# A change to a kernel

A Trainium2 kernel in raw Bass. Each change is traced through the code before it is run; then its result is given, and at the end why.

## The inputs

From the reference program:

~~~python
D_MODEL = 1024
BATCH = 1
SEQ = 256
DEPTH = 2
GLA_HEADS = 4
GLA_DK = 64
GLA_DV = 128
GLA_RANK = 16
GLA_TAU = 16.0
GLA_CHUNK = 64
DIFF_HEADS = 4
DIFF_DH = 64
DIFF_DV = 2 * DIFF_DH
Q_BLOCK = 128
A_QK = GLA_HEADS * GLA_DK
A_V = GLA_HEADS * GLA_DV
B_QK = DIFF_HEADS * 2 * DIFF_DH
B_V = DIFF_HEADS * DIFF_DV
EVEN_IN = 2 * A_QK + 2 * A_V + GLA_RANK + 2 * B_QK + B_V
EVEN_MIX = A_V + B_V
DIL_PATTERNS = ((128, 1), (512, 4), (2048, 16))
DIL_GROUPS = 3
DIL_HEADS = 4
DIL_DH = 128
ODD_IN = DIL_GROUPS * 3 * DIL_HEADS * DIL_DH
ODD_MIX = DIL_HEADS * DIL_DH
D_FF = 2816
CONV_W = 3
EPS = 1e-6
N_EVEN = (DEPTH + 1) // 2
N_ODD = DEPTH // 2
POOL_WINDOWS = (2, 4, 8, 16)
N_POOL_GROUPS = len(POOL_WINDOWS)
POOL_GROUP_DIM = D_MODEL // 8
POOL_DIM = N_POOL_GROUPS * POOL_GROUP_DIM
N_HEADS = D_MODEL // 128
QK_NOPE = 64
QK_ROPE = 32
V_DIM = 64
Q_LORA = 384
KV_LORA = 256
ROPE_THETA = 10000.0
ATTN_DIM = N_HEADS * V_DIM
D_FF_2 = 4 * D_MODEL
N_MOD = 6
def setup_inputs(seed=0):
    out = dict(first_inputs(seed))
    for name, value in second_inputs(seed + 1).items():
        if name != "x":
            out[name + "_2"] = value
    return out
def setup_inputs(seed=0):
    import zlib
    import numpy as np
    out = dict(_drawn_inputs(seed))
    spreads = {}
    factors = {'norm_ffn': 3.012,
     'ev_b_a': 3.027,
     'ev_gla_gain': 6.297,
     'ev_dq_gain': 4.661,
     'ev_dk_gain': 5.014,
     'ev_lq1': 6.112,
     'ev_lk1': 8.0,
     'ev_diff_gain': 4.82,
     'od_q_gain': 8.0,
     'od_k_gain': 8.0,
     'ffn_conv_b': 6.172,
     'ln1_g_2': 8.0,
     'ln2_g_2': 6.445,
     'b_ada_2': 3.816,
     'q_norm_g_2': 8.0,
     'w_uq_2': 2.796,
     'kv_norm_g_2': 8.0,
     'w_uk_2': 3.297,
     'pool_scale_2': 8.0,
     'final_g_2': 7.891,
     'ev_lq2': 5.002,
     'ev_lk2': 8.0}
    for name, (base, spread) in spreads.items():
        noise = np.random.default_rng([zlib.crc32(name.encode()), seed]).standard_normal(out[name].shape)
        drawn = base * np.exp(spread * noise) if base else spread * noise
        out[name] = __import__('jax').numpy.asarray(drawn.astype(out[name].dtype))
    for name, factor in factors.items():
        out[name] = (out[name] * factor).astype(out[name].dtype)
    return out
~~~

## The kernel

This version passes the check below. Parts that the changes do not touch are left out, as marked.

~~~python
import itertools
from contextlib import ExitStack
import numpy as np
import concourse.bass as bass
from concourse import mybir
P = 128
TOK = 256
D = 1024
KB = D // P
FF1, FF2 = 2816, 4096
EPS = 1e-6
F32 = mybir.dt.float32
F32R = mybir.dt.float32r
I32 = mybir.dt.int32
U32 = mybir.dt.uint32
ALU = mybir.AluOpType
ACT = mybir.ActivationFunctionType
AX = mybir.AxisListType
RAW, SPLIT, RELU = 3, 3, 3
EARLY, TOP_WORDS = 28, 22448
CHUNK = 2048
NEG = -1e30
EXP_LN, EXP_TANH = "natural_log_exp_and_others", "exp_and_others"
TWO_PI_PARTS = (6.28125, 0.0019302368164062500, 0.0000050703630862)
HALVES = ["evo3", "odo3"] + [f"{tag}_3_{i}" for tag, n in (("down0", 3), ("down1", 3), ("fb0", 4), ("fb1", 4))
                             for i in range(n)] + ["wo0_3", "wo1_3"]
def linear_chunks():
    c = []
    def add(name, src, rows, cols, first=True, last=True, tm=False, diag=False, op="O"):
        ncols = len(cols)
        nb = max(1, ncols // 256) if not diag else 2
        halves = name in HALVES
        apart = halves or ncols == 160
        c.append(dict(name=name, src=src, rows=list(rows), cols=cols, first=first, last=last, tm=tm,
                      diag=diag, op=op, banks=2 if apart else nb, apart=apart, halves=halves and last,
                      width=ncols * (1 if diag else len(rows))))
    def cols(a, n):
        return list(range(a, a + n))
    k8 = range(8)
    o = {"aq": 0, "ak": 256, "av": 512, "ag": 1024, "ar": 1536, "bq": 1552, "bk": 2064, "bv": 2576}
    w = ("ev_w_in", 0)
    for name, base, tm in (("bq0", o["bq"], 0), ("ar", o["ar"], 0), ("bk0", o["bk"], 0), ("bv0", o["bv"], 1), ("bq1", o["bq"] + 256, 0),
                           ("bk1", o["bk"] + 256, 0), ("aq", o["aq"], 0), ("ak", o["ak"], 0), ("av0", o["av"], 1),
                           ("av1", o["av"] + 256, 1), ("bv1", o["bv"] + 256, 1), ("ag0", o["ag"], 0),
                           ("ag1", o["ag"] + 256, 0)):
        add(name, w, k8, cols(base, 16 if name == "ar" else 256), tm=bool(tm))
    def out_proj(tag, src, op="O"):
        for p in range(4):
            add(f"{tag}{p}", src, k8, cols(256 * p, 256), op=op)
    def conv_ffn(l):
        for j in range(11):
            add(f"up{l}g{j}", ("ffn_w_up", l), k8, cols(256 * j, 256))
            add(f"up{l}v{j}", ("ffn_w_up", l), k8, cols(FF1 + 256 * j, 256))
        for p in range(4):
            for i, r in enumerate((range(0, 8), range(8, 16), range(16, 22))):
                add(f"down{l}_{p}_{i}", ("ffn_w_down", l), r, cols(256 * p, 256), i == 0, i == 2, op="A")
    out_proj("evo", ("ev_w_out", 0), "M")
    conv_ffn(0)
    for kinds in ((0, 1), (2,)):
        for hp in range(2):
            for g in range(3):
                for s in kinds:
                    add(f"od{hp}{g}{s}", ("od_w_in", 0), k8, cols(g * 1536 + s * 512 + hp * 256, 256), tm=s == 2)
    for p in range(4):
        add(f"odo{p}", ("od_w_out", 0), range(4), cols(256 * p, 256), op="D")
    conv_ffn(1)
    nope = [h * 96 + i for h in range(8) for i in range(64)]
    rope = [h * 96 + 64 + i for h in range(8) for i in range(32)]
    for l in range(2):
        w = ("w_in_2", l)
        add(f"cq{l}a", w, k8, cols(512, 256))
        add(f"cq{l}b", w, k8, cols(768, 128) + cols(1152, 32))
        add(f"ckv{l}", w, k8, cols(896, 256))
        add(f"u{l}0", w, k8, cols(0, 256))
        add(f"uqr{l}", ("w_uq_2", l), range(3), rope, op="Q")
        add(f"uqn{l}", ("w_uq_2", l), range(3), nope, op="Q")
        add(f"u{l}1", w, k8, cols(256, 256))
# ... lines 78 to 108 left out
NB, SB0, SB1, TB, OB = 3, 4, 5, 6, 7
# ... lines 110 to 145 left out
def columns():
# ... lines 147 to 151 left out
    for name, n in (("ones", 128), ("eps", 1), ("ident", 128), ("ones64", 128), ("gla_mask", 128), ("causal", 256),
# ... lines 153 to 160 left out
def build(nc, xT, stream, ada, cond, consts_d, params_d, positions, out):
    CH, _ = linear_chunks()
# ... lines 163 to 166 left out
    with ctx:
# ... lines 168 to 173 left out
        def col(name, a=0, n=None):
            kind, at, size = where[name]
            t = consts if kind == "consts" else params
            return t[:, at + a:at + a + (size - a if n is None else n)]
# ... lines 178 to 192 left out
        rn = sb("rn", [P, TOK])
# ... lines 194 to 231 left out
        crow = sb("crow", [P, D], F32, top)
        top.close()
        adaln = ExitStack()
        adaw = [sb(f"adaw{i}", [P, 2, D], F32, adaln) for i in range(3)]
# ... lines 236 to 283 left out
        adax = [f(f"adax{i}", [P, 2, D]) for i in range(2)]
        ffn2.close()
        ps = [ctx.enter_context(nc.psum_tensor(f"bank{i}", [P, 2, TOK], F32)) for i in range(8)]
        raw_in = [sem(f"raw_in{i}") for i in range(RAW)]
        names = """ones_in gains_in consts_in params_in late_in x_in0 x_in1 pos_in high_ready low_ready products_done
            trig_angle trig_done lam_sums lam_exp lam_done dve_chain act_chain pool_chain
            half_done x_half x_updated square_half squares_ready squares_added first_high act_shifted sumsq_ready rstd_ready normed operand_high operand_low
# ... lines 291 to 301 left out
        S = {n: sem(n) for n in names}
# ... lines 303 to 311 left out
        MLA_OUT = (OB, NB)
        BEHIND_NORM = ("bq0", "up0g0", "od000", "up1g0", "cq0a", "fa0_0", "cq1a", "fa1_0")
        def gain_and_shift(i):
            if i < 4:
                return col("norm_mix" if i % 2 == 0 else "norm_ffn", 8 * (i // 2), 8), None
# ... lines 317 to 339 left out
        def projection(names, i, after=None):
# ... lines 341 to 558 left out
        def _(sp):
# ... lines 560 to 562 left out
            sp.dma_start(consts[:, 0:129], consts_d[:, 0:129]).then_inc(S["ones_in"], 16)
            sp.dma_start(params[:, 0:32], params_d[:, 0:32]).then_inc(S["gains_in"], 16)
            for ch in CH:
                n, w = ch["n"], ch["width"]
                if n == RAW:
# ... lines 568 to 571 left out
                    sp.dma_start(posi[:], positions.to_broadcast([P, TOK])).then_inc(S["pos_in"], 16)
# ... lines 573 to 578 left out
            sp.wait_ge(S["normed"], 36)
# ... lines 580 to 582 left out
        def _(pe):
# ... lines 584 to 591 left out
            def operand_wait(name):
                if name == "bq0":
                    return S["operand_low"], lambda k: FILLS["n0"] + k // 2 + 1
                if name == "evo0":
                    return S["operand_low"], lambda k: FILLS["mix0"] + MIX_ORDER.index(k) // 2 + 1
                if name in ("up0g0", "up1g0"):
                    return S["operand_low"], lambda k: FILLS["n1" if name[2] == "0" else "n3"] + k // 2 + 1
                if name == "od000":
                    return S["operand_low"], lambda k: FILLS["n2"] + k // 2 + 1
                if name == "odo0":
                    return S["operand_low"], lambda k: FILLS["mix1"] + k // 2 + 1
                if name.startswith("down") and name.split("_")[1] == "0":
                    l = int(name[4])
                    return S["act_low"], lambda k: 11 * l + k // 2 + 1
                if name.startswith("cq") and name.endswith("a"):
                    l = int(name[2])
                    return S["operand_low"], lambda k: FILLS[f"n{4 + 2 * l}"] + k // 2 + 1
                if name.startswith("uqr"):
                    return S["cq_low"], lambda k: int(name[3]) + 1
                if name.startswith("uk"):
                    return S["ckv_low"], lambda k: int(name[2]) + 1
                if name.startswith("wp"):
                    return S["pooled_low"], lambda k: 2 * int(name[2]) + 2
                if name.startswith("pp") and name.endswith("0"):
                    return S["y_low"], lambda k: 2 * int(name[2]) + k // 2 + 1
                if name.startswith("pa") and name.endswith("_0"):
                    return S["att_low"], lambda k: 2 * int(name[2]) + k // 2 + 1
                if name.startswith("wo") and name.endswith("_0"):
                    return S["operand_low"], lambda k: FILLS[f"merged{name[2]}"] + k // 2 + 1
                if name.startswith("fa") and name.endswith("_0"):
                    return S["operand_low"], lambda k: FILLS[f"n{5 + 2 * int(name[2])}"] + k // 2 + 1
                if name.startswith("fb") and name.split("_")[1] == "0":
                    return S["act2_low"], lambda k: 16 * int(name[2]) + k // 2 + 1
                return None
            def chunk(name):
                ch = BY[name]
                n, rows, width = ch["n"], ch["rows"], ch["width"]
                wh, wl = high[n % SPLIT], low[n % SPLIT]
                act = "A" if ch["op"] == "A" and name[0] == "d" else "B" if ch["op"] == "A" else ch["op"]
                oh, ol = {"O": (OH, OL), "A": (AH, AL), "B": (BH, BL), "Q": (SQH, SQL), "C": (SCH, SCL),
                          "M": (XH, XL), "D": (YH, YL)}[act]
                waits, seen = operand_wait(name), 0
                ncols = len(ch["cols"])
                parts = [(c0, min(P, ncols - c0)) for c0 in range(0, ncols, P)]
                pe.wait_ge(S["low_ready"], n + 1)
                if ch["first"]:
                    for i in range(ch["banks"]):
                        claim(bank_of(ch, i))
                def need(k):
                    nonlocal seen
                    if waits is not None and waits[1](k) > seen:
                        seen = waits[1](k)
                        pe.wait_ge(waits[0], seen)
                def out_of(b):
                    if ch["apart"]:
                        return ps[bank_of(ch, b)][0:parts[b][1], 0, :]
                    return ps[bank_of(ch, b // 2)][0:parts[b][1], b % 2, :]
                def high_part_first(turns):
                    blocks = range(ncols // P)
                    for at in range(0, len(turns), 2):
                        some = turns[at:at + 2]
                        if at == 0 and name in BEHIND_NORM:
                            pe.wait_ge(S["first_high"], BEHIND_NORM.index(name) + 1)
                        else:
                            pe.wait_ge(HIGH_OF[waits[0]], waits[1](some[-1]))
                        for k in some:
                            if k == turns[1] and name in BEHIND_NORM:
                                pe.wait_ge(HIGH_OF[waits[0]], waits[1](k))
                            for b in blocks:
                                o = ps[bank_of(ch, b // 2)][:, b % 2, :]
                                w = slice((k - rows[0]) * ncols + b * P, (k - rows[0]) * ncols + (b + 1) * P)
                                one = k == turns[0] and b % 2 == 0
                                pe.matmul(o, wl[:, w], oh[:, k, :], start=one, stop=False, skip_group_check=True)
                                pe.matmul(o, wh[:, w], oh[:, k, :], start=False, stop=False, skip_group_check=True)
                        pe.wait_ge(waits[0], waits[1](some[-1]))
                        for k in some:
                            for b in blocks:
                                o = ps[bank_of(ch, b // 2)][:, b % 2, :]
                                w = slice((k - rows[0]) * ncols + b * P, (k - rows[0]) * ncols + (b + 1) * P)
                                mm = pe.matmul(o, wh[:, w], ol[:, k, :], start=False, stop=k == turns[-1],
                                               skip_group_check=True)
                    return mm
                if ch["tm"]:
                    for t in range(2):
                        for i, k in enumerate(rows):
                            need(k)
                            o = (ps[bank_of(ch)][:, t, :] if ncols == 256 else
                                 ps[bank_of(ch, t)][:].rearrange("p a b -> p (a b)"))
                            w = slice(i * ncols, (i + 1) * ncols)
                            tk = slice(t * P, (t + 1) * P)
                            pe.matmul(o, ol[:, k, tk], wh[:, w], start=i == 0, stop=False)
                            pe.matmul(o, oh[:, k, tk], wl[:, w], start=False, stop=False)
                            mm = pe.matmul(o, oh[:, k, tk], wh[:, w], start=False, stop=i == len(rows) - 1)
                elif waits is not None and waits[0] in HIGH_OF and not ch["diag"]:
                    mm = high_part_first(MIX_ORDER if ch["op"] == "M" else list(rows))
                else:
                    blocks = range(len(parts))
                    turns = MIX_ORDER if ch["op"] == "M" else rows
                    if ch["diag"]:
                        steps = [(0, b, b) for b in blocks]
                    elif ch["halves"]:
                        steps = [(k - rows[0], k, b) for b in blocks for k in turns]
                    else:
                        steps = [(k - rows[0], k, b) for k in turns for b in blocks]
                    for i, k, b in steps:
                        need(k)
                        o = out_of(b)
                        w = slice(i * ncols + parts[b][0], i * ncols + sum(parts[b]))
                        one = ch["first"] and (ch["diag"] or k == turns[0]) and (ch["apart"] or b % 2 == 0)
                        end = ch["last"] and (ch["diag"] or k == turns[-1])
                        pe.matmul(o, wl[:, w], oh[:, k, :], start=one, stop=False, skip_group_check=True)
                        pe.matmul(o, wh[:, w], ol[:, k, :], start=False, stop=False, skip_group_check=True)
                        mm = pe.matmul(o, wh[:, w], oh[:, k, :], start=False, stop=end, skip_group_check=True)
                        if ch["halves"] and end and b == 0:
                            mm.then_inc(S["half_done"], 1)
                mm.then_inc(S["products_done"], 1)
                if ch["last"]:
                    for i in range(ch["banks"]):
                        free_after[bank_of(ch, i)] = freed_by(ch, i)
            def sumsq(a):
# ... lines 712 to 714 left out
                if p == 2:
                    claim(NB)
                    if i == 0:
                        pe.wait_ge(S["ones_in"], 16)
                    pe.wait_ge(S["squares_added"], i + 1)
                    pe.matmul(ps[NB][:, 0, :], col("ones"), h[:, 0, :], start=True, stop=False)
# ... lines 721 to 725 left out
                pe.matmul(ps[NB][:, 0, :], col("ones"), h[:, 6, :], start=False, stop=False)
                pe.wait_ge(S["squares_ready"], 4 * i + 4)
                pe.matmul(ps[NB][:, 0, :], col("ones"), h[:, 7, :], start=False, stop=True).then_inc(S["sumsq_ready"], 1)
                free_after[NB] = (S["rstd_ready"], i + 1)
            def late(_):
                pe.wait_ge(S["late_in"], 32)
            def unit(u):
                bank = UNIT_SUMS.get(u, NB)
# ... lines 734 to 737 left out
                pe.matmul(ps[bank][:].rearrange("p a b -> p (a b)"), col("ones64" if u < 4 else "ones"),
                          sq[u % 2][:].rearrange("p a b -> p (a b)"), start=True, stop=True).then_inc(S["unit_sums"], 1)
                free_after[bank] = (S["unit_rstd"], u + 1)
            def la_(_):
# ... lines 742 to 744 left out
                for b in range(2):
                    mm = pe.matmul(ps[TB][:, b, :], col("w_a2", b * P, P)[0:16], ar[:], start=True, stop=True)
                mm.then_inc(S["la_done"], 1)
                free_after[TB] = (S["la_biased"], 1)
            def ket(_):
                pe.wait_ge(S["gla_k"], 1)
                claim(TB)
                for t in range(2):
                    for b in range(2):
                        mm = pe.transpose(ps[TB][:, t, b * P:(b + 1) * P], la[:, b, t * P:(t + 1) * P], col("ident"))
# ... lines 755 to 808 left out
            def diff_t(u):
# ... lines 810 to 812 left out
                for kt in range(u % 2 + 1):
                    mm = pe.transpose(ps[TB][:, u % 2, kt * P:(kt + 1) * P], W[u % 2][:, kt * P:(kt + 1) * P],
                                      col("ident"))
# ... lines 816 to 844 left out
            def dil_t(a):
# ... lines 846 to 849 left out
                for i in range(3):
                    o = ps[TB][:].rearrange("p a b -> p (a b)")[:, i * P:(i + 1) * P]
                    mm = pe.transpose(o, DS[u % 2][:, (3 * part + i) * P:(3 * part + i + 1) * P], col("ident"))
# ... lines 853 to 888 left out
            def krot(l):
                pe.wait_ge(S["kr_copied"], l + 1)
                claim(TB)
                pe.matmul(ps[TB][0:32, 0, :], col("rot", 0, 32)[0:32], kr[:], start=True, stop=True)\
                    .then_inc(S["krot_done"], 1)
                free_after[TB] = (S["krope_done"], l + 1)
            def wide(a):
# ... lines 896 to 898 left out
                claim(NB)
                blocks = range(3) if which == 0 else range(3, 5)
                for k in blocks:
                    mm = pe.matmul(ps[NB][:, 0, :], col("ones"), za[:, k, :], start=k == blocks[0], stop=k == blocks[-1])
                mm.then_inc(S["wide_sums"], 1)
                free_after[NB] = (S["wide_rstd"], i + 1)
            def qrot(l):
                pe.wait_ge(S["qr_copied"], l + 1)
                claim(TB)
                pe.matmul(ps[TB][:].rearrange("p a b -> p (a b)"), col("rot"), qr[:].rearrange("p a b -> p (a b)"),
# ... lines 909 to 924 left out
            def mla_t(a):
# ... lines 926 to 930 left out
                for kt in range(u % 2 + 1):
                    mm = pe.transpose(ps[TB][:, u % 2, kt * P:(kt + 1) * P], MS[u % 2][:, kt * P:(kt + 1) * P],
                                      col("ident"))
# ... lines 934 to 961 left out
        def _(act):
            chain, split_to = [0], [0]
            def link(ins):
                chain[0] += 1
                ins.then_inc(S["act_chain"], 1)
                act.wait_ge(S["act_chain"], chain[0])
# ... lines 968 to 982 left out
            def unit(u):
# ... lines 984 to 986 left out
                link(act.activation(rb[u % 2][:], ps[UNIT_SUMS.get(u, NB)][:], ACT.Ln, scale=1.0 / (64 if u < 4 else 128),
                                    bias=col("eps")))
                act.activation(rb[u % 2][:], rb[u % 2][:], ACT.Exp, scale=-0.5).then_inc(S["unit_rstd"], 1)
            def chunk(name):
# ... lines 991 to 1009 left out
                elif name.startswith("up"):
# ... lines 1011 to 1014 left out
                    for i in range(2):
                        t = (44 * l + 22 * v + 2 * j + i) * 4
                        ins = act.activation(dst[:, i, :], ps[b][:, i, :], ACT.Identity, scale=col("conv", t + 2, 1),
                                             bias=col("conv", t + 3, 1))
# ... lines 1019 to 1031 left out
                    act.activation(za[:, 3:5, :], ps[b][:], ACT.Square).then_inc(S["wide_squares"], 1)
                elif name[0] == "u" and name[1].isdigit():
                    j = int(name[2])
                    act.activation(up[:, 2 * j:2 * j + 2, PAD:], ps[b][:], ACT.Copy).then_inc(S["u_ready"], 1)
                elif name.startswith("uqn"):
                    for i in range(2):
                        for half in range(2):
                            ins = act.activation(MQ[0:64, 4 * i + half:4 * i + 4:2, :],
                                                 ps[bank_of(ch, i)][64 * half:64 * half + 64], ACT.Copy)
                        ins.then_inc(S["q_nope"], 1)
                elif name.startswith("uqr"):
                    act.activation(qr[:], ps[b][:], ACT.Copy).then_inc(S["qr_copied"], 1)
                elif name.startswith("uv"):
                    for t in range(2):
                        act.activation(mv[:, t, :], ps[bank_of(ch, t)][:].rearrange("p a b -> p (a b)"), ACT.Copy)\
                            .then_inc(S["mv_ready"], 1)
                elif name.startswith("gz"):
                    p = int(name[4])
                    act.activation((za, zb)[name[3] == "b"][:, 2 * p:2 * p + 2, :], ps[b][:], ACT.Tanh, scale=0.5)\
                        .then_inc(S["gates_raw"], 1)
                elif name.startswith("wp"):
                    l = int(name[2])
                    for g in range(4):
                        ins = act.activation(p1[:, g, PAD:], ps[bank_of(ch, g // 2)][:, g % 2, :], ACT.Copy,
                                             scale=col("pool_scale", 4 * l + g, 1))
                        if g % 2:
                            ins.then_inc(S["y_ready"], 1)
                elif name.startswith("fa"):
                    l, p = int(name[2]), int(name.split("_")[1])
                    if p >= RELU:
                        act.wait_ge(S["act2_low"], 16 * l + p - RELU + 1)
                    act.activation(rl[p % RELU][:], ps[b][:], ACT.Relu).then_inc(S["relu_done"], 1)
                elif name.startswith("pa"):
                    l, i2 = int(name[2]), int(name[-1])
                    for p in (2 * i2, 2 * i2 + 1):
                        act.wait_ge(S["merged"], 4 * l + p + 1)
                        act.activation(OH[:, 2 * p:2 * p + 2, :], h[:, 2 * p:2 * p + 2, :], ACT.Copy, scale=0.5)\
                            .then_inc(S["operand_high"], 1)
            def high_after(name):
                if BY[name]["n"] not in BEFORE_NORM.values():
                    high_upto(BY[name]["n"] + SPLIT)
            def first_split(_):
                high_upto(0)
            def square(a):
                i, p = a
                if i == 0:
                    act.wait_ge(S[f"x_in{p // 2}"], 16)
                elif p == 3:
                    act.wait_ge(S["x_half"], i)
                    act.activation(h[:, 6, :], x[:, 6, :], ACT.Square).then_inc(S["square_half"], 1)
                    act.wait_ge(S["x_updated"], 4 * i)
                    act.activation(h[:, 7, :], x[:, 7, :], ACT.Square).then_inc(S["squares_ready"], 1)
                    return
                else:
                    act.wait_ge(S["x_updated"], 4 * (i - 1) + p + 1)
                act.activation(h[:, 2 * p:2 * p + 2, :], x[:, 2 * p:2 * p + 2, :], ACT.Square)\
                    .then_inc(S["squares_ready"], 1)
            def norm(i):
                if i == 0:
                    act.wait_ge(S["ones_in"], 16)
                    act.wait_ge(S["gains_in"], 16)
                act.wait_ge(S["sumsq_ready"], i + 1)
                link(act.activation(rn[:], ps[NB][:, 0, :], ACT.Ln, scale=1.0 / D, bias=col("eps")))
                act.activation(rn[:], rn[:], ACT.Exp, scale=-0.5).then_inc(S["rstd_ready"], 1)
                if i < 8:
                    g, shift = gain_and_shift(i)
                    def scaled(dst, k):
                        if shift is None:
                            return act.activation(dst, h[:, k, :], ACT.Copy, scale=g[:, k:k + 1])
                        return act.activation(dst, h[:, k, :], ACT.Identity, scale=g[:, k:k + 1], bias=shift[:, k:k + 1])
                    for p in range(4):
                        act.wait_ge(S["normed"], 4 * i + p + 1)
                        ins = scaled(OH[:, 2 * p, :], 2 * p)
                        if p == 0:
                            ins.then_inc(S["first_high"], 1)
                        scaled(OH[:, 2 * p + 1, :], 2 * p + 1).then_inc(S["operand_high"], 1)
                        if shift is not None and p % 2:
                            if p == 3:
                                act.wait_ge(S["operand_low"], FILLS[f"n{i}"] + 2)
                            scaled(sq[1][:, 0, :], 2 * p)
                            scaled(sq[1][:, 1, :], 2 * p + 1).then_inc(S["act_shifted"], 1)
                high_upto(SPLIT - 1 if i == 0 else BEFORE_NORM[i] + SPLIT)
            def late(_):
                act.wait_ge(S["late_in"], 32)
            def turns(_):
                act.preload_act_table_set("silu_and_others")
                act.wait_ge(S["trig_angle"], 1)
                act.activation(sinT[:], ang[:], ACT.Sin)
                act.activation(cosT[:], turn[:], ACT.Sin).then_inc(S["trig_done"], 1)
            def lam(_):
                act.wait_ge(S["lam_sums"], 1)
                act.activation(small[:, 4:6], small[:, 2:4], ACT.Exp).then_inc(S["lam_exp"], 1)
            def ar_(_):
                act.activation(ar[:], ps[OB][0:16, 0, :], ACT.Copy).then_inc(S["ar_copied"], 1)
            def la_(_):
                act.wait_ge(S["la_done"], 1)
                for b in range(2):
                    ins = act.activation(la[:, b, :], ps[TB][:, b, :], ACT.Identity, bias=col("b_a", b, 1))
                ins.then_inc(S["la_biased"], 1)
                act.wait_ge(S["la_biased"], 1)
                link(act.activation(ebl[:], la[:], ACT.Abs))
                link(act.activation(ebl[:], ebl[:], ACT.Exp, scale=-1.0))
                act.activation(ebl[:], ebl[:], ACT.Ln, bias=col("ones", 0, 1)).then_inc(S["la_log"], 1)
            def la_exps(_):
                act.wait_ge(S["la_diff"], 1)
                act.activation(eb[:], bc[:], ACT.Exp, scale=1 / 16).then_inc(S["gate_exps"], 1)
                act.activation(enb[:], bc[:], ACT.Exp, scale=-1 / 16).then_inc(S["gate_exps"], 1)
                act.activation(ebl[:], ebl[:], ACT.Exp, scale=1 / 16).then_inc(S["gate_exps"], 1)
            def ket(_):
                act.wait_ge(S["ket_done"], 1)
                for cc in range(3):
                    r = slice(64 * (cc % 2), 64 * (cc % 2) + 64)
                    ins = act.activation(keT[:, cc, :], ps[TB][r, cc // 2, :], ACT.Copy)
                ins.then_inc(S["ket_copied"], 1)
            def gated(hp):
                if hp == 0:
                    act.wait_ge(S["silu_ag"], 1)
                    act.activation(sg[:, 0:2, :], sg[:, 0:2, :], ACT.Silu).then_inc(S["gate_ready"], 1)
            def mix(a):
                p, _ = a
                if p < 2:
                    act.wait_ge(S["mix_ready"], p + 1)
# ... lines 1154 to 1159 left out
            def softmax_exp(scores, sums, src, neg_max, total, scale, inc):
                act.wait_ge(*scores)
                act.activation(src, src, ACT.Exp, bias=neg_max, scale=scale, accum_out=total).then_inc(inc, 1)
            def diff_s(u):
                act.wait_ge(S["diff_max"], u + 1)
                nk = P * (u % 2 + 1)
                for cc in range(2):
                    ins = act.activation(Sb[u % 2][:, cc, 0:nk], Sb[u % 2][:, cc, 0:nk], ACT.Exp, scale=0.125,
                                         bias=stat[:, u % 2, 2 + cc:3 + cc], accum_out=stat[:, u % 2, 4 + cc:5 + cc])
# ... lines 1169 to 1175 left out
            def dil_s(u):
                act.wait_ge(S["dil_max"], u + 1)
                nk = P * (u % 2 + 1)
                act.activation(DS[u % 2][:, 0:3 * nk], DS[u % 2][:, 0:3 * nk], ACT.Exp, scale=128 ** -0.5,
                               bias=dstat[:, u % 2, 1:2], accum_out=dstat[:, u % 2, 2:3]).then_inc(S["dil_exp"], 1)
# ... lines 1181 to 1191 left out
            def ada_cond(_):
                act.dma_start(crow[:], cond.to_broadcast([P, D])).then_inc(S["c_in"], 16)
# ... lines 1194 to 1220 left out
            def wide(a):
# ... lines 1222 to 1226 left out
                link(act.activation(rn[:], ps[NB][:, 0, :], ACT.Ln, scale=1.0 / (384, 256)[which], bias=col("eps")))
                act.activation(rn[:], rn[:], ACT.Exp, scale=-0.5).then_inc(S["wide_rstd"], 1)
# ... lines 1229 to 1247 left out
            def mla_s(a):
# ... lines 1249 to 1251 left out
                act.activation(MS[u % 2][:, 0:nk], MS[u % 2][:, 0:nk], ACT.Exp, scale=96 ** -0.5,
                               bias=mstat[:, u % 2, 1:2], accum_out=mstat[:, u % 2, 2:3]).then_inc(S["mla_exp"], 1)
# ... lines 1254 to 1284 left out
        def _(dve):
            chain, split_to = [0], [0]
            def link(ins):
                chain[0] += 1
                ins.then_inc(S["dve_chain"], 1)
                dve.wait_ge(S["dve_chain"], chain[0])
# ... lines 1291 to 1346 left out
            def chunk(name):
# ... lines 1348 to 1365 left out
                    dve.tensor_tensor(la[:], ps[b][:], ebl[:], ALU.mult).then_inc(S["gla_k"], 1)
                elif name.startswith("evo"):
                    add_to_x(b, int(name[3]))
                elif name.startswith("odo"):
                    add_to_x(b, int(name[3]))
                elif name.startswith("down") and ch["last"]:
                    add_to_x(b, int(name.split("_")[1]))
                elif name.startswith("up"):
                    l, j, v = int(name[2]), int(name[4:]), int(name[3] == "v")
                    dst = (cg, cv)[v][j % 2]
                    dve.wait_ge(S["conv_init"], 22 * l + 2 * j + v + 1)
                    for tap in (1, 0):
                        d = 2 - tap
                        for i in range(2):
                            t = (44 * l + 22 * v + 2 * j + i) * 4
                            ins = dve.scalar_tensor_tensor(out=dst[:, i, d:], in0=ps[b][:, i, 0:TOK - d],
                                                           scalar=col("conv", t + tap, 1), in1=dst[:, i, d:],
                                                           op0=ALU.mult, op1=ALU.add)
                        if tap:
                            link(ins)
                    ins.then_inc(S["conv_done"], 1)
                elif name.startswith("uk"):
                    for i in range(2):
                        for half in range(2):
                            ins = dve.tensor_copy(MK[0:64, 4 * i + half:4 * i + 4:2, :],
                                                  ps[bank_of(ch, i)][64 * half:64 * half + 64])
                        ins.then_inc(S["k_nope"], 1)
                elif name.startswith("pp"):
                    l, i2 = int(name[2]), int(name[-1])
                    dve.wait_ge(S["gates_raw"], 8 * l + 4)
                    for i in range(2):
                        p = 2 * i2 + i
                        dve.scalar_tensor_tensor(out=h[:, 2 * p:2 * p + 2, :], in0=za[:, 2 * p:2 * p + 2, :], scalar=1.0,
                                                 in1=ps[bank_of(ch, i)][:], op0=ALU.add, op1=ALU.mult)\
                            .then_inc(S["gated_a"], 1)
                elif name.startswith("pa"):
                    l, i2 = int(name[2]), int(name[-1])
                    dve.wait_ge(S["gates_raw"], 8 * l + 8)
                    dve.wait_ge(S["gated_a"], 4 * l + 4)
                    for i in range(2):
                        p = 2 * i2 + i
                        hp_ = h[:, 2 * p:2 * p + 2, :]
                        zp = zb[:, 2 * p:2 * p + 2, :]
                        link(dve.scalar_tensor_tensor(out=zp, in0=zp, scalar=1.0, in1=ps[bank_of(ch, i)][:],
                                                      op0=ALU.add, op1=ALU.mult))
                        if i:
                            merged_low(l, p - 1)
                        dve.tensor_tensor(hp_, hp_, zp, ALU.add).then_inc(S["merged"], 1)
                    merged_low(l, 2 * i2 + 1)
                elif name.startswith("wo"):
                    l = int(name[2])
                    add_to_x(b, int(name[-1]), mod[:, l, 16:24])
                elif name.startswith("fb") and ch["last"]:
                    l = int(name[2])
                    add_to_x(b, int(name.split("_")[1]), mod[:, l, 40:48])
            def low_after(name):
                if BY[name]["n"] not in BEFORE_NORM.values():
                    low_upto(BY[name]["n"] + SPLIT)
            def norm(i):
                dve.wait_ge(S["rstd_ready"], i + 1)
                if i == 8:
                    g = col("final_g")
                    for p in range(4):
                        for k in (2 * p, 2 * p + 1):
                            ins = dve.scalar_tensor_tensor(out=h[:, k, :], in0=x[:, k, :], scalar=g[:, k:k + 1], in1=rn[:],
                                                           op0=ALU.mult, op1=ALU.mult)
                        ins.then_inc(S["normed"], 1)
                    return
                g, shift = gain_and_shift(i)
                marks = {}
                def times_rstd(p):
                    dve.tensor_tensor(h[:, 2 * p:2 * p + 2, :], x[:, 2 * p:2 * p + 2, :],
                                      rn[:].rearrange("p (a b) -> p a b", a=1).to_broadcast([P, 2, TOK]), ALU.mult)\
                        .then_inc(S["normed"], 1)
                def shifted(p):
                    dve.wait_ge(S["normed"], 4 * i + p + 1)
                    for k in (2 * p, 2 * p + 1):
                        ins = dve.tensor_scalar(sq[0][:, k % 2, :], h[:, k, :], g[:, k:k + 1], shift[:, k:k + 1], ALU.mult,
                                                ALU.add)
                    ins.then_inc(S["dve_chain"], 1)
                    chain[0] += 1
                    marks[p] = chain[0]
                def low_of(p):
                    dve.wait_ge(S["operand_high"], FILLS[f"n{i}"] + p + 1)
                    if shift is None:
                        for k in (2 * p, 2 * p + 1):
                            ins = dve.scalar_tensor_tensor(out=OL[:, k, :], in0=h[:, k, :], scalar=g[:, k:k + 1],
                                                           in1=OH[:, k, :], op0=ALU.mult, op1=ALU.subtract)
                    else:
                        if p % 2:
                            dve.wait_ge(S["act_shifted"], 2 * (i - 4) + p // 2 + 1)
                        else:
                            dve.wait_ge(S["dve_chain"], marks[p])
                        ins = dve.tensor_tensor(OL[:, 2 * p:2 * p + 2, :], sq[p % 2][:], OH[:, 2 * p:2 * p + 2, :],
                                                ALU.subtract)
                    ins.then_inc(S["operand_low"], 1)
                if shift is None:
                    if i == 0:
                        dve.wait_ge(S["gains_in"], 16)
                    times_rstd(0), times_rstd(1), low_of(0), times_rstd(2), low_of(1), times_rstd(3), low_of(2), low_of(3)
                else:
                    times_rstd(0), times_rstd(1), shifted(0), low_of(0), times_rstd(2), shifted(2), low_of(1)
                    times_rstd(3), low_of(2), low_of(3)
                low_upto(SPLIT - 1 if i == 0 else BEFORE_NORM[i] + SPLIT)
            def late(_):
                dve.wait_ge(S["late_in"], 32)
            def lam(_):
                dve.wait_ge(S["params_in"], 16)
                v = col("lam").rearrange("p (a b) -> p a b", a=4)
                lt = lamt[:, 0:128].rearrange("p (a b) -> p a b", a=2)
                link(dve.tensor_tensor(lt, v[:, 0::2, :], v[:, 1::2, :], ALU.mult))
                dve.reduce_sum(small[:, 2:4], lt, AX.X).then_inc(S["lam_sums"], 1)
                dve.wait_ge(S["lam_exp"], 1)
                link(dve.tensor_tensor(small[:, 6:7], small[:, 5:6], small[:, 4:5], ALU.subtract))
                link(dve.tensor_scalar(gain8, col("diff_gain"), 1.0 - LAMBDA_INIT, None, ALU.mult))
                link(dve.tensor_scalar(neglam, small[:, 6:7], -LAMBDA_INIT, None, ALU.add))
            def la_(_):
                dve.wait_ge(S["la_log"], 1)
                link(dve.scalar_tensor_tensor(out=la[:], in0=la[:], scalar=0.0, in1=ebl[:], op0=ALU.min,
                                              op1=ALU.subtract))
                for b in range(2):
                    for cc in range(4):
                        ck = slice(64 * cc, 64 * cc + 64)
                        ins = dve.tensor_tensor_scan(out=bc[:, b, ck], data0=col("ones", 0, 64), data1=la[:, b, ck],
                                                     initial=0.0, op0=ALU.mult, op1=ALU.add)
                link(ins)
                b4 = bc[:].rearrange("p b (c t) -> p (b c) t", c=4)
                dve.tensor_tensor(ebl[:].rearrange("p b (c t) -> p (b c) t", c=4), b4[:, :, 63:64].to_broadcast([P, 8, 64]),
                                  b4, ALU.subtract).then_inc(S["la_diff"], 1)
            def la_exps(_):
                dve.wait_ge(S["gate_exps"], 3)
                for half in range(2):
                    e4 = eb[64 * half:64 * half + 64].rearrange("p b (c t) -> p b c t", c=4)
                    ins = dve.tensor_copy(dec[:, half::2, :], e4[:, :, :, 63])
                link(ins)
            def unit(u):
# ... lines 1502 to 1504 left out
                if u < 4:
                    hp, k = u // 2, u % 2
                    for half in range(2):
                        r = slice(64 * half, 64 * half + 64)
                        ins = dve.scalar_tensor_tensor(out=(Qd, Kd)[k][:, half, 2 * hp:2 * hp + 2, :],
                                                       in0=ps[bank_of(BY[("bq0", "bk0", "bq1", "bk1")[u]])][r],
                                                       scalar=col(("dq_gain", "dk_gain")[k])[r], in1=rb[u % 2][r],
                                                       op0=ALU.mult, op1=ALU.mult)
                    ins.then_inc(S["unit_normed"], 1)
                elif u < 8:
                    p = {6: 0, 7: 1, 4: 2, 5: 3}[u]
                    dve.scalar_tensor_tensor(out=h[:, 2 * p:2 * p + 2, :], in0=ps[UNIT_AT[u]][:],
                                             scalar=col("gla_gain") if p < 2 else gain8, in1=rb[u % 2][:],
                                             op0=ALU.mult, op1=ALU.mult).then_inc(S["unit_normed"], 1)
                else:
                    hp, g, k = (u - 8) // 6, (u - 8) % 6 // 2, u % 2
                    dve.scalar_tensor_tensor(out=(dq, dk)[k][hp][g][:], in0=ps[bank_of(BY[f"od{hp}{g}{k}"])][:],
                                             scalar=col(("od_q_gain", "od_k_gain")[k]), in1=rb[u % 2][:],
                                             op0=ALU.mult, op1=ALU.mult).then_inc(S["unit_normed"], 1)
            def gla_att(_):
                dve.wait_ge(S["att_zero"], 1)
                for i in range(2):
                    dve.wait_ge(S["att_done"], i + 1)
                    mask = col("gla_mask").bitcast(U32).rearrange("p (a b) -> p a b", a=1).to_broadcast([P, 4, P])
# ... lines 1529 to 1531 left out
            def gla_kv(_):
                for cc in range(3):
# ... lines 1534 to 1537 left out
                    else:
                        dve.wait_ge(S["state_ready"], cc)
                        link(dve.tensor_tensor(st[cc][:], st[cc - 1][:], dec[:, :, cc:cc + 1].to_broadcast([64, 4, P]),
# ... lines 1541 to 1552 left out
            def diff_s(u):
# ... lines 1554 to 1556 left out
                m = col("causal")[:, TOK - nk:TOK].rearrange("p (a b) -> p a b", a=1).to_broadcast([P, 2, nk])
# ... lines 1558 to 1573 left out
            def dil_s(u):
                qt = u % 2
                nk = P * (qt + 1)
                m = col(f"dil{qt}").rearrange("p (g k) -> p g k", g=3)
# ... lines 1578 to 1611 left out
            def mod_(seg):
# ... lines 1613 to 1615 left out
                dve.tensor_tensor(m, m, col("b_ada", 8 * seg, 8), ALU.add)\
                    .then_inc(S["mod_ready"], 1)
                if part in (1, 4):
                    dve.wait_ge(S["mod_ready"], seg + 1)
                    which = part // 3
                    link(dve.scalar_tensor_tensor(out=gmod[:, l, which, :], in0=m, scalar=1.0,
                                                  in1=col(("ln1", "ln2")[which], 8 * l, 8), op0=ALU.add,
# ... lines 1623 to 1629 left out
            def wide(a):
# ... lines 1631 to 1633 left out
                if which == 0:
                    for k in range(3):
                        o = ps[bank_of(BY[f"cq{l}a"])][:, k, :] if k < 2 else ps[bank_of(BY[f"cq{l}b"])][:, 0, :]
                        ins = dve.scalar_tensor_tensor(out=zb[:, k, :], in0=o, scalar=col("q_norm", 3 * l + k, 1),
                                                       in1=rn[:], op0=ALU.mult, op1=ALU.mult)
# ... lines 1639 to 1642 left out
                else:
                    for k in range(2):
                        ins = dve.scalar_tensor_tensor(out=zb[:, 3 + k, :], in0=ps[bank_of(BY[f"ckv{l}"])][:, k, :],
                                                       scalar=col("kv_norm", 2 * l + k, 1), in1=rn[:],
# ... lines 1647 to 1651 left out
            def qrot(l):
                dve.wait_ge(S["qrot_done"], l + 1)
                bc2 = lambda t: t[:].rearrange("p (a b) -> p a b", a=1).to_broadcast([P, 2, TOK])
# ... lines 1655 to 1673 left out
            def mla_s(a):
# ... lines 1675 to 1680 left out
                link(dve.tensor_tensor(S_, ps[(SB0, SB1)[u % 2]][:, 0, 0:nk], col("causal")[:, TOK - nk:TOK], ALU.add))
# ... lines 1682 to 1706 left out
        def _(pool):
            chain = [0]
            def link(ins):
                chain[0] += 1
                ins.then_inc(S["pool_chain"], 1)
                pool.wait_ge(S["pool_chain"], chain[0])
            def trig(_):
# ... lines 1714 to 1718 left out
                link(pool.tensor_scalar(ang[:], ang[:], col("inv_freq"), None, ALU.mult))
# ... lines 1720 to 1754 left out
            def krot(l):
                pool.wait_ge(S["krope_done"], l + 1)
                zero_pads(l)
                src = kr[:].rearrange("p (a b) -> p a b", a=1).to_broadcast([32, 8, TOK])
                pool.tensor_copy(MK[64:96], src).then_inc(S["kfull"], 1)
            def pool_(l):
# ... lines 1761 to 1766 left out
                for j, buf in enumerate((p1, p2)):
                    for g in (j, j + 2):
                        w = 2 << g
                        link(pool.tensor_tensor(buf[:, g, PAD:PAD + 16], buf[:, g, PAD:PAD + 16],
                                                col("cnt", 16 * g, 16), ALU.mult))
# ... lines 1772 to 1780 left out
def shape_constants():
# ... lines 1782 to 1799 left out
    c["eps"] = np.full((P, 1), EPS)
# ... lines 1801 to 1803 left out
        _, at, n = where[name]
# ... lines 1805 to 1813 left out
        _, c0, n = where[name]
# ... lines 1815 to 1844 left out
def kernel(**inputs):
# ... lines 1846 to 1848 left out
    _, total = linear_chunks()
    xT = np.ascontiguousarray(np.asarray(i["x"])[0].T.reshape(KB, P, TOK).transpose(1, 0, 2))
    wa = np.asarray(i["w_ada_2"]).reshape(2, D, 6, 4, 2, P).transpose(0, 2, 3, 5, 4, 1)
    arrays = {
        "xT": xT, "stream": lay_stream(i), "ada": np.ascontiguousarray(wa).reshape(-1),
        "cond": np.ascontiguousarray(np.asarray(i["c_2"]).reshape(1, D)),
# ... lines 1855 to 1864 left out
    return np.ascontiguousarray(y.transpose(1, 0, 2).reshape(D, TOK).T)[None]
~~~

## The check

Each version is built for the chip and then run in the instruction-level simulator with its race detector on. The run must end, and the outputs must be finite and agree with the reference within bounds. A version can fail by a data race, a semaphore race, a deadlock, NaN or inf, wrong values, a read of memory that it has not written, or a refusal by the build. The simulator fills memory that was never written with NaN and refuses most reads of bytes that still belong to an earlier tile. The race detector takes semaphore waits and drains, with what follows from them, as order. Queue order serves between TensorE's matmuls and transposes, except in the row-tile case below; on another engine it does not order a compute instruction's write after an earlier compute instruction's read, whatever the distance. It also counts as data races, when nothing orders them, two engines on one PSUM bank and 32-partition quadrant, reads included; two matmuls from different row tiles of one tiling mode into one bank and quadrant; and two Pool instructions in which different Q7 cores both read or both write the same 16 partitions, the cores being counted from each operand's start partition. A wait on an engine's compute instruction covers its earlier compute instructions. Most reads of SBUF or PSUM bytes last written under another tensor's name are refused, padding included.

## Change 1, to the kernel above

~~~diff
--- before.py
+++ after.py
@@ -1088,11 +1088,7 @@
                     .then_inc(S["squares_ready"], 1)
             def norm(i):
                 if i == 0:
-                    act.wait_ge(S["ones_in"], 16)
                     act.wait_ge(S["gains_in"], 16)
-                act.wait_ge(S["sumsq_ready"], i + 1)
-                link(act.activation(rn[:], ps[NB][:, 0, :], ACT.Ln, scale=1.0 / D, bias=col("eps")))
-                act.activation(rn[:], rn[:], ACT.Exp, scale=-0.5).then_inc(S["rstd_ready"], 1)
                 if i < 8:
                     g, shift = gain_and_shift(i)
                     def scaled(dst, k):
@@ -1422,9 +1418,12 @@
                 if BY[name]["n"] not in BEFORE_NORM.values():
                     low_upto(BY[name]["n"] + SPLIT)
             def norm(i):
+                dve.wait_ge(S["sumsq_ready"], i + 1)
+                dve.tensor_scalar(rn[:], ps[NB][:, 0, :], D * EPS, -0.5, ALU.add, ALU.mult).then_inc(S["rstd_ready"], 1)
                 dve.wait_ge(S["rstd_ready"], i + 1)
                 if i == 8:
                     g = col("final_g")
+                    link(dve.tensor_scalar(rn[:], rn[:], D ** 0.5, None, ALU.mult))
                     for p in range(4):
                         for k in (2 * p, 2 * p + 1):
                             ins = dve.scalar_tensor_tensor(out=h[:, k, :], in0=x[:, k, :], scalar=g[:, k:k + 1], in1=rn[:],
@@ -1434,9 +1433,9 @@
                 g, shift = gain_and_shift(i)
                 marks = {}
                 def times_rstd(p):
-                    dve.tensor_tensor(h[:, 2 * p:2 * p + 2, :], x[:, 2 * p:2 * p + 2, :],
-                                      rn[:].rearrange("p (a b) -> p a b", a=1).to_broadcast([P, 2, TOK]), ALU.mult)\
-                        .then_inc(S["normed"], 1)
+                    dve.scalar_tensor_tensor(out=h[:, 2 * p:2 * p + 2, :], in0=x[:, 2 * p:2 * p + 2, :], scalar=D ** 0.5,
+                                             in1=rn[:].rearrange("p (a b) -> p a b", a=1).to_broadcast([P, 2, TOK]),
+                                             op0=ALU.mult, op1=ALU.mult).then_inc(S["normed"], 1)
                 def shifted(p):
                     dve.wait_ge(S["normed"], 4 * i + p + 1)
                     for k in (2 * p, 2 * p + 1):
~~~

### Trace

**Step 1. Hunks in order.**
- ScalarE `norm(i)`: drops the waits on `ones_in` and `sumsq_ready`, the `Ln` of `ps[NB]` into `rn` (with its `act_chain` link), and the `Exp` that incremented `rstd_ready`.
- VectorE `norm(i)`, start: adds a wait on `sumsq_ready` ≥ i+1 and a `tensor_scalar` from `ps[NB][:, 0, :]` [128, 256] to `rn`. Its scalars are `D * EPS` and -0.5, its ops `ALU.add, ALU.mult`, and it increments `rstd_ready`.
- VectorE, i == 8: adds a linked in-place multiply of `rn` by `D ** 0.5`.
- `times_rstd(p)`: becomes `scalar_tensor_tensor`, `(x * 32) * rn`, same output and same `normed` increment.

**Step 2. Operands.** `tensor_scalar` has one PSUM input, fp32, and writes SBUF, which VectorE may do. `scalar_tensor_tensor` reads `x` and the broadcast `rn`, both in SBUF and both from partition 0, with an immediate scalar. The in-place `rn` multiply keeps its shape. No space is added.

**Step 3. Semaphore counts.** `rstd_ready` had one increment per norm, from ScalarE. It still has one per norm, now from VectorE: after i = 0 it is 1, after i = 4 it is 5, after i = 8 it is 9. PE's `free_after[NB] = (S["rstd_ready"], i + 1)` therefore still means that the reader of bank NB has finished. `link` in ScalarE counts only its own calls, so removing one leaves `act_chain` consistent. In VectorE the i == 8 link adds one to both counter and semaphore.

**Step 4. Removed waits.** Does ScalarE lose an order that it needs? For i < 8, each `scaled` still waits for `normed` ≥ 4i+p+1. That increment comes from a VectorE instruction issued after `sumsq_ready` ≥ i+1 was seen, so PE's earlier work is still covered through it. For i = 8 ScalarE has no normed read. `ones_in` guarded `col("eps")`. PE waits for `ones_in` before its first sum of squares, and VectorE's wait on `sumsq_ready` carries that on to `normed`, so the later `Ln` in `unit` is ordered too.

**Step 5. `rn` write after earlier reads on VectorE.** Queue order alone does not cover the new write of `rn` after the previous norm's four `times_rstd` reads. `low_of(3)` waits for `operand_high` ≥ `FILLS[...]`+4. ScalarE makes that increment after waiting for `normed` ≥ 4i+4, so the reads have ended. For the first trip there is no earlier reader. The `wide` code also uses `rn`; VectorE's waits around it are partly left out, though `operand_high` and `sumsq_ready` come later in the chain. The read after the write is covered by the retained `dve.wait_ge(S["rstd_ready"], i + 1)`, and at i == 8 by `link`.

**Step 6. Bank NB.** PE stops its sum with `.then_inc(S["sumsq_ready"], 1)`. VectorE waits for it, then reads. PE's next `claim(NB)` waits on `rstd_ready`. No other engine reads NB in that window on the printed lines.

**Step 7. The arithmetic.** What does `rn` hold now? The old pair gave exp(-0.5 · ln(s/D + EPS)) = (s/D + EPS)^-0.5. For the new form to match, `rn` must be (s + D·EPS)^-0.5, since 32 · (s + D·EPS)^-0.5 is the same number. The constants 1024·1e-6 and -0.5 and the factor 32 all fit a power. The op written is `ALU.mult`, however, so `rn` = -0.5 · (s + 0.001024). Nothing else raises to a power: the `rstd_ready` instruction is directly followed by its use.

**Step 8. Norm 0 by number.** With x of order 1, s ≈ 1024. The old multiplier was about 1. The new one is 32 · (-512) = -16384. `h` is then about -1.6e4 · x, and `OH`, `OL` carry it into every projection.

**Step 9. Does it stay finite?** Question: do later norms hide the scale? The unit norms rescale q and k of the differential heads by true `Ln`/`Exp`, but the gate path has none. `ar` is a linear projection of the operand, thousands in size. `la` = `w_a2`·`ar` + bias is in the hundreds or thousands, with both signs likely. `la_` forms min(la, 0) - log(1 + exp(-|la|)), large and negative for many tokens, and scans it over 64 tokens into `bc`. `la_exps` takes `enb = exp(-bc / 16)`. A mean of only -100 per token gives bc = -6400 and exp(400), beyond fp32's limit near exp(88.7). `enb` becomes inf, while `eb` becomes 0, and their combination gives NaN.

**Step 10. If the gate weights were small.** The GLA and differential outputs are renormalised, but the silu of `ag` is near 1e4, so x after the mix is about 1e4. Norm 1: s ≈ 1e11, multiplier ≈ -16·s ≈ -1.6e12, h ≈ 1e16. The FFN is gated (`cg` with `cv`), so a product is near 1e32. After `down0`, `square` of x is near 1e64, over fp32's 3.4e38. Inf follows again, before norm 2 ends. Each norm roughly cubes its input, so finiteness through eight norms and the final one is not plausible.

**Step 11. Weighing.** Legality, counts, the `rn` reuse and bank NB hold on the printed lines. The certain fault is `ALU.mult` where an inverse square root is required, present on every schedule. Its first effect is finite but wrong by about four orders of magnitude. Overflow then follows within layer 0, in `enb` or in the squares for norm 2, well before any output can be compared. The forecast is inf or NaN on the way, with finite wrong values as the lesser possibility.

Verdict before the run: it produces NaN or inf (chance of passing: 2 in 100).

### Result

The version produced NaN or inf.

~~~text
NonfiniteError: dt.float32@bc_set:[[512, 128], [1, 512]]_acted has 64364 nonfinite elements, 98.211669921875%
~~~

## Trying a fix

Steps 7 and 9 found this fault: `ALU.mult` leaves `rn` at -0.5 · (s + 0.001024). The message's 64364 nonfinite float32 values, 98.2% of a [128, 512] `bc_set` access, fit step 9's exponentials of `bc`. The second op must raise to -0.5.

~~~diff
--- before.py
+++ after.py
@@ -1420,5 +1420,5 @@
             def norm(i):
                 dve.wait_ge(S["sumsq_ready"], i + 1)
-                dve.tensor_scalar(rn[:], ps[NB][:, 0, :], D * EPS, -0.5, ALU.add, ALU.mult).then_inc(S["rstd_ready"], 1)
+                dve.tensor_scalar(rn[:], ps[NB][:, 0, :], D * EPS, -0.5, ALU.add, ALU.pow).then_inc(S["rstd_ready"], 1)
                 dve.wait_ge(S["rstd_ready"], i + 1)
                 if i == 8:
~~~

With the power, `rn` is (s + D·EPS)^-0.5, and the retained factor `D ** 0.5` restores the old multiplier in every norm, the last included. No count, wait or buffer changes. The remaining risks are a refusal of `ALU.pow` by the build, or a race over `rn` or bank `NB` that the early stop hid, in lines left out around `wide`. The printed waits order both, so a pass is likely. Chance of passing: 88 in 100.

The patched version was refused by the build.

~~~text
DOES NOT COMPILE: (TensorScalarPtr: I-14341)Source Kernel "kernel:"File "kernel.py",line 1422 [INTERNAL_ERROR] [NCC_IXCG864] ISA check failed
 6# 0x000055E80040459B in bin/walrus_driver
[cut]
~~~

### A second try, on top of the first

The first cause was right, but its patch fell short: with `ALU.mult` the build accepted the instruction, and with `ALU.pow` the ISA check NCC_IXCG864 refuses the `TensorScalarPtr` of kernel line 1422. That is likely the norm's `dve.tensor_scalar`, where only this op changed. So (s + D·EPS)^-0.5 has to come from other VectorE operations. Multiplies and adds suffice: the bits of s + D·EPS, taken as an integer, times -0.5 plus 1597463007 give a start within about 3.5%, and three Newton steps y(1.5 - 0.5·s·y²) bring it to fp32 rounding. `ps[NB]` keeps s until the last step increments `rstd_ready`. `h[:, 0, :]` serves as scratch: `sumsq_ready` ends PE's read of it, and the norm overwrites it next. Restoring `Ln` and `Exp` on ScalarE would undo the change.

~~~diff
--- before.py
+++ after.py
@@ -1420,5 +1420,15 @@
             def norm(i):
                 dve.wait_ge(S["sumsq_ready"], i + 1)
-                dve.tensor_scalar(rn[:], ps[NB][:, 0, :], D * EPS, -0.5, ALU.add, ALU.pow).then_inc(S["rstd_ready"], 1)
+                link(dve.tensor_scalar(rn[:], ps[NB][:, 0, :], D * EPS, None, ALU.add))
+                link(dve.tensor_scalar(rn[:].bitcast(I32), rn[:].bitcast(I32), -0.5, 1597463007.0, ALU.mult, ALU.add))
+                for step in range(3):
+                    link(dve.tensor_tensor(h[:, 0, :], rn[:], rn[:], ALU.mult))
+                    link(dve.scalar_tensor_tensor(out=h[:, 0, :], in0=ps[NB][:, 0, :], scalar=D * EPS, in1=h[:, 0, :],
+                                                  op0=ALU.add, op1=ALU.mult))
+                    link(dve.tensor_scalar(h[:, 0, :], h[:, 0, :], -0.5, 1.5, ALU.mult, ALU.add))
+                    ins = dve.tensor_tensor(rn[:], rn[:], h[:, 0, :], ALU.mult)
+                    if step < 2:
+                        link(ins)
+                ins.then_inc(S["rstd_ready"], 1)
                 dve.wait_ge(S["rstd_ready"], i + 1)
                 if i == 8:
~~~

Only multiplies and adds remain, so the refused op is gone, and `rn` reaches the value the factor `D ** 0.5` expects. Each dependent pair is linked, and `rstd_ready` still rises once per norm, after the last read of `NB`. The new risks are the integer view of `rn`, should the build or simulator treat it otherwise than as a conversion to fp32 and back, and the left-out uses of `h` and `rn`. A pass is more likely than not. Chance of passing: 77 in 100.

The patched version passed the check.

In the run the integer start with three Newton steps stayed within the bounds and showed no race; the patched version was not run on a chip. The patch cures the fault, and `rstd_ready` stays on VectorE. It gives up the single instruction: fourteen stand there, thirteen linked, with `ps[NB]` held until the last. The first try's "must raise to -0.5" is false: multiplies and adds suffice.

## Why change 1 failed

The rule comes from the code: a two-op instruction computes the ops that are written, and `ALU.add, ALU.mult` contains no power or root, whatever its constants suggest. Before the change the `Ln` and `Exp` pair on ScalarE formed the inverse square root. The Trainium skill gives both engines fp32 arithmetic, so a chip would form the same wrong factor; that is harm, and no chip run was made.

The trace in hindsight. The forecast was right. Step 7 decided it, and step 9 named a place that fits the message's `bc_set`, `enb = exp(-bc / 16)`.

Step 8 says `OH`, `OL` carry it "into every projection". False: norm 0 fills the operand only for the projections from `bq0` to `ag1`; other fills follow.

Step 9's size of `la` was an estimate, since no weights are printed. Step 10's route through the squares was not reached. Step 5 leaned on left-out `wide` lines; the pass of the patched version showed no race there. Step 7 found the missing power, but the build then refused `ALU.pow` in that instruction, so naming the power was not yet a repair.

To carry over. When a change replaces a computation, here an `Ln`/`Exp` inverse square root, with one two-op instruction, evaluate the written ops on a typical value. Constants that suit a power prove nothing if the op is `ALU.mult`; then follow the scale to the first step that can overflow, here an `Exp`. Ask also whether the build accepts the power in that instruction.
